# A change to a kernel

A Trainium2 kernel in raw Bass. Each change is traced through the code before it is run; then its result is given, and at the end why.

## The inputs

From the reference program:

~~~python
D_MODEL = 2048
BATCH = 1
SEQ = 256
DEPTH = 1
DEC_BATCH = 8
DEC_SEQ = 1
PAST_LEN = 1024
PAGE_SIZE = 128
N_HEADS = 8
HEAD_DIM = 64
V_DIM = 2 * HEAD_DIM
ATTN_QK = N_HEADS * 2 * HEAD_DIM
ATTN_WIDTH = N_HEADS * V_DIM
D_CONV = 1024
CONV_WIDTH = 3
D_FF = 5632
ROPE_THETA = 500000.0
ROT_DIM = HEAD_DIM // 4
Q_BLOCK = 128
LN_EPS = 1e-5
NEG_INF = -1e30
DEEPNORM_ALPHA = (2.0 * DEPTH) ** 0.25
DEEPNORM_BETA = (8.0 * DEPTH) ** -0.25
SPLIT_SIZES = (ATTN_QK, ATTN_QK, ATTN_WIDTH, D_CONV, D_CONV, D_CONV, D_MODEL, D_MODEL)
SPLIT_OFFSETS = [int(o) for o in np.cumsum(SPLIT_SIZES)[:-1]]
D_IN = int(sum(SPLIT_SIZES))
kernel_name = 'hybrid_diffattn_shortconv_macaron_deepnorm_step'
_drawn_inputs = setup_inputs
def setup_inputs(seed: int = 0) -> dict:
    key = jax.random.key(seed)
    ks = jax.random.split(key, 24)
    n_pages = PAST_LEN // PAGE_SIZE
    n_used = DEC_BATCH * n_pages
    n_pool = n_used + (n_used + 3) // 4
    def nrm(k, shape, scale):
        return jax.random.normal(k, shape, jnp.float32) * scale
    return {
        'x_prompt': nrm(ks[0], (BATCH, SEQ, D_MODEL), 1.0),
        'x_sample': nrm(ks[1], (DEC_BATCH, DEC_SEQ, D_MODEL), 1.0),
        'cache_k': nrm(ks[2], (DEPTH, n_pool, PAGE_SIZE, N_HEADS, V_DIM), 1.0),
        'cache_v': nrm(ks[3], (DEPTH, n_pool, PAGE_SIZE, N_HEADS, V_DIM), 1.0),
        'state_conv': nrm(ks[4], (DEPTH, DEC_BATCH, CONV_WIDTH - 1, D_CONV), 1.0),
        'page_table': jax.random.permutation(ks[5], n_pool)[:n_used].reshape(DEC_BATCH, n_pages).astype(jnp.int32),
        'ln_g': 1.0 + nrm(ks[6], (DEPTH, 3, D_MODEL), 0.02),
        'ln_b': nrm(ks[7], (DEPTH, 3, D_MODEL), 0.02),
        'ffn1_w_gate': nrm(ks[8], (DEPTH, D_MODEL, D_FF), D_MODEL ** -0.5),
        'ffn1_w_up': nrm(ks[9], (DEPTH, D_MODEL, D_FF), D_MODEL ** -0.5),
        'ffn1_w_down': nrm(ks[10], (DEPTH, D_FF, D_MODEL), D_FF ** -0.5 * DEEPNORM_BETA),
        'w_in': nrm(ks[11], (DEPTH, D_MODEL, D_IN), D_MODEL ** -0.5),
        'conv_w': nrm(ks[12], (DEPTH, CONV_WIDTH, D_CONV), CONV_WIDTH ** -0.5),
        'lambda_q1': nrm(ks[13], (DEPTH, HEAD_DIM), 0.1),
        'lambda_k1': nrm(ks[14], (DEPTH, HEAD_DIM), 0.1),
        'lambda_q2': nrm(ks[15], (DEPTH, HEAD_DIM), 0.1),
        'lambda_k2': nrm(ks[16], (DEPTH, HEAD_DIM), 0.1),
        'subln_g': 1.0 + nrm(ks[17], (DEPTH, V_DIM), 0.02),
        'w_attn_out': nrm(ks[18], (DEPTH, ATTN_WIDTH, D_MODEL), ATTN_WIDTH ** -0.5 * DEEPNORM_BETA),
        'w_conv_out': nrm(ks[19], (DEPTH, D_CONV, D_MODEL), D_CONV ** -0.5 * DEEPNORM_BETA),
        'w_o': nrm(ks[20], (DEPTH, D_MODEL, D_MODEL), D_MODEL ** -0.5 * DEEPNORM_BETA),
        'ffn2_w_gate': nrm(ks[21], (DEPTH, D_MODEL, D_FF), D_MODEL ** -0.5),
        'ffn2_w_up': nrm(ks[22], (DEPTH, D_MODEL, D_FF), D_MODEL ** -0.5),
        'ffn2_w_down': nrm(ks[23], (DEPTH, D_FF, D_MODEL), D_FF ** -0.5 * DEEPNORM_BETA),
    }
def setup_inputs(seed=0):
    import zlib
    import numpy as np
    out = dict(_drawn_inputs(seed))
    spreads = {}
    factors = {'lambda_q1': 7.841, 'lambda_k1': 8.0, 'lambda_q2': 7.725, 'lambda_k2': 8.0, 'subln_g': 8.0}
    for name, (base, spread) in spreads.items():
        noise = np.random.default_rng([zlib.crc32(name.encode()), seed]).standard_normal(out[name].shape)
        drawn = base * np.exp(spread * noise) if base else spread * noise
        out[name] = __import__('jax').numpy.asarray(drawn.astype(out[name].dtype))
    for name, factor in factors.items():
        out[name] = (out[name] * factor).astype(out[name].dtype)
    return out
~~~

## The kernel

This version passes the check below. Parts that the changes do not touch are left out, as marked.

~~~python
from contextlib import ExitStack, contextmanager
import numpy as np
import concourse.bass as bass
from concourse import mybir
ALU = mybir.AluOpType
ACT = mybir.ActivationFunctionType
F32 = mybir.dt.float32
F32R = mybir.dt.float32r
I32 = mybir.dt.int32
AX = mybir.AxisListType.X
P = 128
D = 2048
T = 256
B = 8
N = T + B
F = 5632
HEADS, HD, VD = 8, 64, 128
DC = 1024
PAGE, PAGES = 128, 8
DT, FT, AT = D // P, F // P, DC // P
KC, MC = 2, 4
RING = 4
LEAD = 3
WC = MC * P
ALPHA = 2.0 ** 0.25
LN_EPS = 1e-5
NORMS = 3
LAMBDA_INIT = 0.8 - 0.6
SCALE = HD ** -0.5
NEG = -1e30
ROT = 8
SLOTS = PAGES + 1
PT = 2
QUARTERS = 4
class Count:
    def __init__(self, n=0):
        self.n, self.term = n, 0
    def __call__(self, ahead=0):
        return self.term + (self.n + ahead)
    def add(self, by=1):
        self.n += by
        return self()
@contextmanager
def loop(eng, times, *steps):
    with eng.Fori(0, times) as i:
        starts = [c.n for c, _ in steps]
        for c, s in steps:
            c.term = i * s
        yield i
        for (c, s), n in zip(steps, starts):
            assert c.n == n + s, (c.n, n, s)
    for (c, s), n in zip(steps, starts):
        c.term, c.n = 0, n + times * s
class Progress:
    def __init__(self):
        self.split = Count()
        self.landed = [Count() for _ in range(RING)]
        self.tiles = Count()
        self.chunks = Count(RING)
        self.out = [Count(MC), Count(MC)]
    def steps(self, chunks):
        return ((self.split, 2 * chunks), *((slot, 16 * 2 * chunks // RING) for slot in self.landed),
                (self.tiles, 2 * (MC - 1)), (self.chunks, 2 * chunks), (self.out[0], MC), (self.out[1], MC))
    def skip_panel(self, banks, chunks):
        self.tiles.add(MC - 1)
        self.chunks.add(chunks)
        self.out[banks].add(MC)
def program(nc, a, out):
    with ExitStack() as ctx:
        def sem(name):
            return ctx.enter_context(nc.semaphore(name))
        top = nc.sbuf_base
        end = nc.sbuf_usable_end
        def at(name, shape, dt=F32, offset=None):
            nonlocal top
            size = int(np.prod(shape[1:])) * 4
            if offset is None:
                top = -(-top // 32) * 32
                offset, top = top, top + size
            assert offset + size <= end, (name, offset, size, end)
            return nc.alloc_sbuf_tensor_at(name, shape, dt, offset=offset)
        TILE = N * 4
        x_at = (top + 31) // 32 * 32
        x_hi = at("x_hi", [P, DT, N], F32R)
        x_lo = at("x_lo", [P, DT, N], F32R)
        y = at("y", [P, DT, N], F32, x_at)
        y_norm = at("y_norm", [P, DT, N], F32, x_at + DT * TILE)
# ... lines 88 to 93 left out
        ln_g = at("ln_g", [P, 3, DT])
        ln_b = at("ln_b", [P, 3, DT])
# ... lines 96 to 108 left out
        mean = at("mean", [P, N])
        mean_sq = at("mean_sq", [P, N])
        rstd = at("rstd", [P, N])
        eps = at("eps", [P, 2])
        warm = at("warm", [P, 1])
# ... lines 114 to 167 left out
        ps = ctx.enter_context(nc.psum_tensor("ps", [P, 8, 512], F32))
# ... lines 169 to 171 left out
        xs_in = sem("xs_in")
        made = sem("made")
        w_landed = [sem(f"w_landed{i}") for i in range(RING)]
        w_hi_ready = sem("w_hi_ready")
        w_lo_ready = sem("w_lo_ready")
        w_used = sem("w_used")
        tile_done = sem("tile_done")
        out_of = [sem("out_of_banks0"), sem("out_of_banks1")]
        x_hi_ready = sem("x_hi_ready")
        x_ready = sem("x_ready")
        h_hi_ready = sem("h_hi_ready")
        h_ready = sem("h_ready")
        dve_step = sem("dve_step")
        lam_prod_ready = sem("lam_prod_ready")
        lam_sum = sem("lam_sum")
        lam_exp = sem("lam_exp")
        ln_first = sem("ln_first")
        ln_first_sum = sem("ln_first_sum")
        ln_shifted = sem("ln_shifted")
        ln_squared = sem("ln_squared")
        ln_partial = sem("ln_partial")
        ln_sums = sem("ln_sums")
        ln_var = sem("ln_var")
        ln_std = sem("ln_std")
        ln_scaled = sem("ln_scaled")
        ln_out = sem("ln_out")
        turned = sem("turned")
        tok_ready = sem("tok_ready")
# ... lines 200 to 250 left out
        q_scratch = nc.dram_tensor("q_scratch", [B, DC], F32, kind="Internal").ap()
        block = ctx.enter_context(nc.Block())
        K_CH, H_CH, A_CH = DT // KC, FT // KC, AT // KC
        FFN_PAIRS = F // WC
        OUT_PAIRS = D // WC // 2
        C_PAIRS = 3 * DC // (2 * WC)
        G_PAIRS = 2 * D // (2 * WC)
        CONSTS, MADE = 16 * 7, 8
        NORM_AFTER = 3, 5
        V_TURN, K_BACK, FIRST_HEAD, HEAD_CH = 1, 5, 7, 5
        VALUE_PANELS = [K_CH, K_CH, A_CH, A_CH]
        PAGES_AFTER = {K_CH: (3, 3, 2, 2, 2, 2, 2, 0), A_CH: (6, 5, 5, 0)}
        TURN_EVEN = {K_CH: 3, A_CH: 2}
        def through_page(chunks, k):
            c = next(c for c in range(chunks) if sum(PAGES_AFTER[chunks][:c + 1]) >= k)
            return c + 1 + k
        def sums_bank(b):
            return 4 * (1 - b // 2 % 2) + (2 if b % 2 == 0 else 0)
        HEAD_NORM = 3
        def at_head(h):
            return FIRST_HEAD + HEAD_CH * h
# ... lines 272 to 274 left out
        def _(sp):
            n = Count()
            pages = Count()
            def chunk(w, k0, col):
                sp.wait_ge(w_lo_ready, n.add())
                s = (n.n - 1) % RING
                src = w[k0 * P:(k0 + KC) * P, bass.ds(col, WC)].rearrange("(k p) n -> p k n", p=P)
                sp.dma_start(w_raw[:, s], src).then_inc(w_landed[s], 16)
            def ffn(gate, up, down):
                with loop(sp, FFN_PAIRS, (n, 2 * K_CH)) as i:
                    for w in (gate, up):
                        for c in range(K_CH):
                            chunk(w, KC * c, i * WC)
                out_proj(down, H_CH)
            def out_pair(w, chunks, i, part=slice(None)):
                for p, c in [(p, c) for p in range(2) for c in range(chunks)][part]:
                    chunk(w, KC * c, i * (2 * WC) + p * WC)
            def out_proj(w, chunks):
                with loop(sp, OUT_PAIRS, (n, 2 * chunks)) as i:
                    out_pair(w, chunks, i)
            def page_numbers(seq):
                return nc.values_load_multi_w_load_instructions(
                    page_ids[0:1, bass.ds(seq * PAGES, PAGES)], engines=[mybir.EngineType.SP],
                    min_val=0, max_val=a["cache_k"].shape[1] - 1)[1]
            def page(cache, p, dst):
                return sp.dma_start(dst, cache[0, bass.ds(p, 1)].rearrange("a k h e -> (a k) (h e)"))
            def w_in_panel(i, p, after=None):
                for c in range(K_CH):
                    chunk(a["w_in"][0], KC * c, i * (2 * WC) + p * WC)
                    if after is not None:
                        after(c)
            def k_page(seq_ids, j, slot, free):
                sp.wait_ge(k_free, free)
                page(a["cache_k"], seq_ids[j], k_slots[slot]).then_inc(k_landed[slot], 16)
            def w_in_pair(i, seq):
                ids = page_numbers(seq)
                for p in range(2):
                    def keys(c):
                        if c % 2 == 1:
                            j = (p * K_CH + c) // 2
                            k_page(ids, j, j % 2, pages.add())
                    w_in_panel(i, p, keys)
# ... lines 317 to 323 left out
            def keys(c):
                if c == 0:
                    return
                for j in (c - 1,) if c < 2 * K_CH - 1 else (c - 1, c):
                    if j % PAGES == 0:
                        seq_ids[:] = page_numbers(j // PAGES)
                    pages.add()
                    k_page(seq_ids, j % PAGES, j % 4, max(j - 1, 1))
# ... lines 332 to 335 left out
            def v_page(number):
                sp.wait_ge(w_lo_ready, n.add())
                s = (n.n - 1) % RING
                page(a["cache_v"], number, w_raw[:, s].rearrange("p k n -> p (k n)")).then_inc(w_landed[s], 16)
            out_pair(a["w_conv_out"][0], A_CH, 0)
            for p, chunks in enumerate(VALUE_PANELS):
                ids = []
                for c in range(chunks):
                    if chunks == K_CH:
                        chunk(a["w_in"][0], KC * c, (2 + C_PAIRS + G_PAIRS) * (2 * WC) + p * WC)
                    else:
                        chunk(a["w_conv_out"][0], KC * c, 2 * WC + (p - 2) * WC)
                    done = sum(PAGES_AFTER[chunks][:c])
                    for k in range(done, done + PAGES_AFTER[chunks][c]):
                        if k % PAGES == 0:
                            ids = page_numbers(2 * p + k // PAGES)
                        v_page(ids[k % PAGES])
            out_proj(a["w_attn_out"][0], A_CH)
            out_proj(a["w_o"][0], K_CH)
            ffn(a["ffn2_w_gate"][0], a["ffn2_w_up"][0], a["ffn2_w_down"][0])
            y_out = out["y_t"].rearrange("(t p) n -> p t n", p=P)
            for i in range(0, DT, MC):
                sp.wait_ge(ln_out, 2 * DT // KC + (i + MC) // KC)
                sp.dma_start(y_out[:, i:i + MC], y_norm[:, i:i + MC]).then_inc(y_stored, 16)
            sp.wait_ge(y_stored, 16 * DT // MC)
            sp.wait_ge(kv_stored, 16 * 4)
            sp.wait_ge(conv_stored, 16 * 2)
        @block.gpsimd
        def _(pool):
            nc.gpsimd.memset(ones[:], 1.0).then_inc(made, 1)
            nc.gpsimd.memset(ident[:], 0.0).then_inc(made, 1)
            nc.gpsimd.memset(mask[:], 0.0).then_inc(made, 1)
            nc.gpsimd.memset(eps[:, 0:1], LN_EPS / ALPHA ** 2).then_inc(made, 1)
            nc.gpsimd.memset(eps[:, 1:2], LN_EPS).then_inc(made, 1)
            pool.wait_ge(made, 5)
            nc.gpsimd.affine_select(out=ident[:], in_=ident[:], compare_op=ALU.not_equal, fill=1.0, base=0,
                                    pattern=[[-1, P]], channel_multiplier=1).then_inc(made, 1)
            for j in (0, 2):
                nc.gpsimd.affine_select(out=mask[:, j], in_=mask[:, j], compare_op=ALU.is_ge, fill=NEG, base=0,
                                        pattern=[[-1, P]], channel_multiplier=1).then_inc(made, 1)
            pool.dma_start(page_ids[:], a["page_table"]).then_inc(page_ids_in, 16)
            for dst, src in ((ln_g, "ln_g"), (ln_b, "ln_b"), (conv_w, "conv_w"), (conv_state, "state_conv"),
                             (rope_cs, "rope"), (subln, "subln_g"), (lam_in, "lambdas")):
                pool.dma_start(dst[:], a[src]).then_inc(const_in, 16)
            pool.wait_ge(q_kept, 1)
            pool.dma_start(q_scratch, q_s[:]).then_inc(q_stored, 16)
            pool.wait_ge(q_stored, 16)
            for b in range(B):
                pool.dma_start(q_bcast[:, b], q_scratch[b:b + 1].broadcast_to([P, DC])).then_inc(qb_landed, 16)
            pool.wait_ge(qb_landed, 16 * B)
            for page in range(B * PAGES):
                if page < 2 * PAGES:
                    slot, uses = page % 4, page // 4 + 1
                else:
                    slot, uses = page % 2, 2 * PAGES // 4 + (page - 2 * PAGES) // 2 + 1
                pool.wait_ge(k_landed[slot], 16 * uses)
                keys = k_slots[slot]
                nc.gpsimd.tensor_tensor(keys, keys, q_bcast[:, page // PAGES], ALU.mult).then_inc(k_mult, 1)
        @block.tensor
        def _(pe):
            n = Count()
            uses = [Count(), Count()]
            def panel(banks, hi, lo, chunks, after=None, ready=None):
                for c in range(chunks):
                    if after is not None and c > 0:
                        after(c - 1)
                    pe.wait_ge(w_lo_ready, n.add() + RING)
                    s = (n.n - 1) % RING
                    if ready is not None:
                        pe.wait_ge(*ready(c))
                    for m in range(MC):
# ... lines 407 to 421 left out
            def pairs(times, hi, lo, chunks, ready=None):
                with loop(pe, times, (n, 2 * chunks), (uses[0], MC), (uses[1], MC)):
                    for banks in range(2):
                        panel(banks, hi, lo, chunks, ready=ready if banks == 0 else None)
            def x_split(base):
                return lambda c: (x_ready, base + c + 1)
            def pair(hi, lo, chunks, ready=None):
                for banks in range(2):
                    panel(banks, hi, lo, chunks, ready=ready if banks == 0 else None)
            def ffn(k, ready, norm):
                pairs(FFN_PAIRS, x_hi, x_lo, K_CH, x_split(ready))
                pe.wait_ge(h_ready, 1 + FFN_PAIRS * k)
                out_and_norm(norm, h_hi, h_lo, H_CH)
            def banks_free():
                for banks in range(2):
                    pe.wait_ge(out_of[banks], uses[banks](MC))
            def all_features(bank, x, start, stop):
                return nc.tensor.matmul(ps[:, bank, 0:N], ones[:], x, start=start, stop=stop)
            def out_and_norm(k, hi, lo, chunks, ready=None):
                pairs(OUT_PAIRS - 1, hi, lo, chunks, ready)
                def first_tiles(c):
                    if c == NORM_AFTER[0]:
                        pe.wait_ge(ln_first, k)
                        all_features(4, one_sum[:], True, True).then_inc(ln_first_sum, 1)
                def most_tiles(c):
                    if c == NORM_AFTER[1]:
                        pe.wait_ge(ln_partial, k)
                        all_features(0, one_sum[:], True, False)
                        all_features(1, sq_sum[:], True, False)
# ... lines 451 to 460 left out
            def to_tokens(z, j):
                w = P if j < PT else B
                bank = 4 + 2 * j if j < PT else (0 if z is z_v else 2)
                for t in range(AT):
                    mm = nc.tensor.transpose(ps[0:w, bank + t // 4, (t % 4) * P:(t % 4 + 1) * P],
                                             z[:, t, j * P:j * P + w], ident[:])
                mm.then_inc(turned, 1)
            def from_tokens():
                for h in range(HEADS):
                    for j in range(PT):
                        mm = nc.tensor.transpose(ps[:, 4 + h // 2, (h % 2) * T + j * P:(h % 2) * T + (j + 1) * P],
                                                 qk_tok[:, j, h * VD:(h + 1) * VD], ident[:])
                mm.then_inc(back, 1)
            pe.sem_inc(w_used, RING)
            for banks in range(2):
                pe.sem_inc(out_of[banks], MC)
            pe.wait_ge(made, MADE)
            ffn(1, 0, 1)
            pair(x_hi, x_lo, K_CH, ready=x_split(DT // KC))
# ... lines 480 to 483 left out
            def q_back(c):
                if c == 3:
                    pe.wait_ge(roped, 1)
                    from_tokens()
                if c == 5:
                    pe.wait_ge(back_ready, 1)
                    pe.wait_ge(lam_prod_ready, 2)
                    nc.tensor.matmul(ps[:, 7, 0:2], ones[0:HD, :], lam_prod[:], start=True, stop=True).then_inc(lam_sum, 1)
# ... lines 492 to 501 left out
            def prompt_scores(h):
                if h == 0:
                    pe.wait_ge(back_ready, 2)
                else:
                    pe.wait_ge(sc_masked, 2 * h)
                for c in range(2):
                    q, k = z_q[c * HD:(c + 1) * HD, h], z_k[c * HD:(c + 1) * HD, h]
                    nc.tensor.matmul(ps[:, 4 + c, 0:P], q[:, 0:P], k[:, 0:P], start=True, stop=True)
                    mm = nc.tensor.matmul(ps[:, 4 + c, P:3 * P], q[:, P:T], k[:, 0:T], start=True, stop=True)
                mm.then_inc(sc_done, 1)
            def turn_attention(h):
                pe.wait_ge(at_ready, h + 1)
                if h >= 1:
                    pe.wait_ge(att_ready, h)
                for b in range(3):
                    mm = nc.tensor.transpose(ps[:, 6, b * P:(b + 1) * P], attn[:, b], ident[:])
                mm.then_inc(at_turned, 1)
            def prompt_values(h):
                pe.wait_ge(att_ready, h + 1)
                if h >= 1:
                    pe.wait_ge(o_ready, h)
                v = v_tok[:, :, h * VD:(h + 1) * VD]
                nc.tensor.matmul(ps[:, 7, 0:P], v[:, 0], attn_t[:, 0], start=True, stop=True)
                nc.tensor.matmul(ps[:, 7, P:T], v[:, 0], attn_t[:, 1], start=True, stop=False)
                nc.tensor.matmul(ps[:, 7, P:T], v[:, 1], attn_t[:, 2], start=False, stop=True).then_inc(pv_done, 1)
# ... lines 527 to 547 left out
                def head_squares(c):
                    if c == HEAD_NORM:
                        pe.wait_ge(out_of[1], uses[1](MC))
                        pe.wait_ge(o_square, i + 1)
                        nc.tensor.matmul(ps[:, 4], ones[:], o_sqp[:].rearrange("p h n -> p (h n)"),
                                         start=True, stop=True).then_inc(o_sumsq, 1)
# ... lines 554 to 557 left out
            def softmax(c):
                if c == 1:
                    pe.wait_ge(out_of[1], uses[1](MC))
                    pe.wait_ge(ss_max1, 1)
                    nc.tensor.transpose(ps[:, 7, 0:P], s_max[:], ident[:]).then_inc(ss_turned, 1)
                if c == A_CH - 1:
                    pe.wait_ge(ss_diag, 1)
                    nc.tensor.matmul(ps[:, 7, 0:P], ones[:], s_diag[:], start=True, stop=True).then_inc(ss_bcast, 1)
                    pe.wait_ge(ss_shift, 1)
            def softmax_sums(c):
                if c == 2:
                    pe.wait_ge(out_of[0], uses[0](MC))
                    pe.wait_ge(ss_sums, 1)
                    nc.tensor.matmul(ps[:, 0, 0:P], ones[:], s_max[:], start=True, stop=True).then_inc(ss_den, 1)
# ... lines 572 to 574 left out
            def by_head(b, seqs=1):
                place = ps[:, 7 - 4 * (b // 2 % 2), b * HEADS:(b + seqs) * HEADS]
                return place.rearrange("p (b h) -> p b h", b=seqs)
            def page_values(b, j):
                pe.wait_ge(w_lo_ready, n.add() + RING)
                s = (n.n - 1) % RING
                bank = sums_bank(b)
                for w in (w_hi, w_lo):
                    for c in range(KC):
                        mm = nc.tensor.matmul(ps[0:2 * HEADS, bank + c], s_weights[:, b, j].rearrange("p c h -> p (c h)"),
                                              w[:, s, c], start=(j == 0 and w is w_hi), stop=(j == PAGES - 1 and w is w_lo))
                mm.then_inc(w_used, 1)
            def turn_seq(b):
                pe.wait_ge(seq_out, b + 1)
                if b % 2 == 0:
                    for h in range(HEADS):
                        nc.tensor.matmul(by_head(b, 2)[:, :, h], v_s[:, h * VD:(h + 1) * VD],
                                         s_attn[0:B, b:b + 2, PAGES, h],
                                         start=(h == 0), stop=False, skip_group_check=True)
                for h in range(HEADS):
                    mm = nc.tensor.matmul(by_head(b)[:, 0, h:h + 1], s_sums[:, h * VD:(h + 1) * VD], own_head[:, h:h + 1],
                                          start=False, stop=True, skip_group_check=True)
                mm.then_inc(seq_turned, 1)
# ... lines 598 to 625 left out
        def _(sc):
            at_ = Progress()
            n, out_n = at_.split, at_.out
            panels_h = Count()
            def split_hi(times):
                for _ in range(times):
                    s = n.n % RING
                    sc.wait_ge(w_used, n(1))
                    sc.wait_ge(w_landed[s], at_.landed[s].add(16))
                    n.add()
                    nc.scalar.activation(w_hi[:, s], w_raw[:, s], ACT.Copy).then_inc(w_hi_ready, 1)
            def take_out(banks, chunks, func, dst):
                at_.chunks.add(chunks)
                for m in range(MC):
                    if m < MC - 1:
                        sc.wait_ge(tile_done, at_.tiles.add())
                    else:
                        sc.wait_ge(w_used, at_.chunks())
                    nc.scalar.activation(dst(m), ps[:, 4 * banks + m, 0:N], func).then_inc(out_of[banks], 1)
                    out_n[banks].add()
            def ffn(norm):
                with loop(sc, FFN_PAIRS, *at_.steps(K_CH), (panels_h, 1)) as i:
                    split_hi(K_CH - 1)
                    sc.wait_ge(h_ready, panels_h(1))
                    take_out(0, K_CH, ACT.Silu, lambda m: hid[:, m])
                    split_hi(K_CH + 1)
                    at_.skip_panel(1, K_CH)
                    sc.wait_ge(out_of[1], out_n[1]())
                    nc.scalar.activation(h_hi[:, bass.ds(i * MC, MC)], hid[:], ACT.Copy).then_inc(h_hi_ready, 1)
                    panels_h.add()
                out_and_norm(norm, H_CH)
            def only_split(times, chunks):
                with loop(sc, times, *at_.steps(chunks)):
                    split_hi(2 * chunks)
                    at_.skip_panel(0, chunks)
                    at_.skip_panel(1, chunks)
            def square(tiles):
                nc.scalar.activation(y_norm[:, tiles], y[:, tiles], ACT.Square).then_inc(ln_squared, 1)
            def out_and_norm(k, chunks):
                only_split(OUT_PAIRS - 1, chunks)
                ends = [chunks, chunks - (LEAD if k == NORMS else 0)]
                split_hi(2 * LEAD)
                sc.wait_ge(ln_shifted, 2 * k - 1)
                square(slice(0, 2 * MC))
                nc.scalar.activation(warm[:], eps[:, 1:2], ACT.Sqrt)
                split_hi(ends[0] - 2 * LEAD + 2)
                sc.wait_ge(ln_shifted, 2 * k)
                square(slice(2 * MC, 3 * MC))
                split_hi(ends[1] - 2)
                at_.skip_panel(0, chunks)
                at_.skip_panel(1, chunks)
                for m in range(MC):
                    sc.wait_ge(out_of[1], out_n[1](m + 1 - MC))
                    square(slice(DT - MC + m, DT - MC + m + 1))
                sc.wait_ge(ln_var, k)
                nc.scalar.activation(rstd[:], mean_sq[:], ACT.Sqrt, bias=eps[:, 0:1]).then_inc(ln_std, 1)
                for i in range(DT // KC):
                    sc.wait_ge(ln_scaled, (k - 1) * DT // KC + i + 1)
                    for t in range(KC * i, KC * (i + 1)):
                        g, b = ln_g[:, k - 1, t:t + 1], ln_b[:, k - 1, t:t + 1]
                        ins = nc.scalar.activation(y_norm[:, t], y[:, t], ACT.Identity, bias=b, scale=g)
                        if k < NORMS:
                            ins = nc.scalar.activation(x_hi[:, t], y[:, t], ACT.Identity, bias=b, scale=g)
                    ins.then_inc(ln_out, 1)
            def z_pair(tile, func=ACT.Copy):
                for banks in range(2):
                    split_hi(K_CH)
                    take_out(banks, K_CH, func, lambda m: tile(MC * banks + m))
            def tokens(dst, j, bank):
                k = tokens.n = tokens.n + 1
                sc.wait_ge(turned, k)
                w = P if j < PT else B
                nc.scalar.activation(dst, ps[0:w, bank:bank + 2].rearrange("p b n -> p (b n)"), ACT.Copy).then_inc(tok_ready, 1)
            tokens.n = 0
            def turned_back(k, z):
                sc.wait_ge(back, k)
                nc.scalar.activation(z[:, :, 0:T], ps[:, 4:8].rearrange("p b (h t) -> p (b h) t", h=2),
                                     ACT.Copy).then_inc(back_ready, 1)
            x_prompt = a["x_prompt_t"].rearrange("(t p) n -> p t n", p=P)
            quarters = [slice(i, i + DT // QUARTERS) for i in range(0, DT, DT // QUARTERS)]
            for i, q in enumerate(quarters):
                sc.dma_start(y_norm[:, q, 0:T], x_prompt[:, q]).then_inc(x_in[i], 16)
                if i == 0:
                    sc.dma_start(y_norm[:, :, T:N], a["x_sample_t"].rearrange("(t p) n -> p t n", p=P)).then_inc(xs_in, 16)
            for i, q in enumerate(quarters):
                sc.wait_ge(x_in[i], 16)
                if i == 0:
                    sc.wait_ge(xs_in, 16)
                nc.scalar.activation(x_hi[:, q], y_norm[:, q], ACT.Copy).then_inc(x_hi_ready, 1)
                if i < LEAD:
                    split_hi(1)
            sc.wait_ge(made, MADE)
            sc.wait_ge(const_in, CONSTS)
            ffn(norm=1)
            z_pair(lambda m: z_q[:, m])
            tokens(qk_tok[0:B, 2], 2, 2)
            tokens(qk_tok[:, 0], 0, 4)
            tokens(qk_tok[:, 1], 1, 6)
            split_hi(4)
            turned_back(1, z_q)
            split_hi(2)
            sc.wait_ge(lam_sum, 1)
            nc.scalar.activation(lam[:, 0:2], ps[:, 7, 0:2], ACT.Exp).then_inc(lam_exp, 1)
            split_hi(K_CH - 6)
            take_out(0, K_CH, ACT.Copy, lambda m: z_k[:, m])
            split_hi(K_CH)
            take_out(1, K_CH, ACT.Copy, lambda m: z_k[:, MC + m])
            z_pair(lambda m: z_v[:, m])
# ... lines 734 to 739 left out
            def prompt_exp(h):
                sc.wait_ge(sc_max, h + 1)
                for c in range(2):
                    for j in range(2):
                        blocks = prob[:, c, 0:1] if j == 0 else prob[:, c, 1:3]
                        i = 2 * c + j
                        nc.scalar.activation(blocks, blocks, ACT.Exp, bias=stats[:, 4 + i:5 + i],
                                             accum_out=stats[:, 8 + i:9 + i]).then_inc(sc_exp, 1)
            def attention_turned(h):
                sc.wait_ge(at_turned, h + 1)
                if h >= 1:
                    sc.wait_ge(pv_done, h)
                nc.scalar.activation(attn_t[:], ps[:, 6, 0:3 * P].rearrange("p (b q) -> p b q", b=3),
                                     ACT.Copy).then_inc(att_ready, 1)
            def prompt_out(h):
                sc.wait_ge(pv_done, h + 1)
                nc.scalar.activation(o_all[:, h, 0:T], ps[:, 7, 0:T], ACT.Copy).then_inc(o_ready, 1)
            z_all = z_c[:].rearrange("p c t n -> p (c t) n")
            for x in range(LEAD, 2 * C_PAIRS * K_CH + LEAD):
# ... lines 759 to 762 left out
                if x == K_BACK + LEAD:
                    turned_back(2, z_k)
                    sc.wait_ge(tok_ready, 9)
                    for dst, src in (("k_prompt", qk_tok[:, 0:PT]), ("v_prompt", v_tok[:])):
                        sc.dma_start(out[dst].rearrange("(j p) e -> p j e", p=P), src).then_inc(kv_stored, 16)
                    for dst, src in (("k_sample", qk_tok[0:B, 2]), ("v_sample", v_s[:])):
                        sc.dma_start(out[dst], src).then_inc(kv_stored, 16)
                for h in range(HEADS):
                    if x == at_head(h) + HEAD_CH - 1 + LEAD:
# ... lines 772 to 784 left out
            def head_norm(i):
                nc.scalar.activation(o_sqp[:], o_all[:, bass.ds(i * 2, 2), 0:T], ACT.Square).then_inc(o_square, 1)
                split_hi(HEAD_NORM + 1)
                sc.wait_ge(o_sumsq, i + 1)
                nc.scalar.activation(o_sqp[:].rearrange("p h n -> p (h n)"), ps[:, 4], ACT.Sqrt,
                                     bias=eps[:, 1:2], scale=1.0 / VD).then_inc(o_std, 1)
                split_hi(K_CH - (HEAD_NORM + 1))
            sc.wait_ge(o_ready, HEADS)
# ... lines 793 to 808 left out
            sc.wait_ge(ss_shift, 1)
            nc.scalar.activation(scores[:], scores[:], ACT.Exp, scale=SCALE).then_inc(ss_exp, 1)
            sc.wait_ge(o_normed, G_PAIRS - 1)
            nc.scalar.activation(o_sqp[:], o_all[:, HEADS - 2:HEADS, 0:T], ACT.Square).then_inc(o_square, 1)
# ... lines 813 to 818 left out
            def sums_out(b):
                sc.wait_ge(w_used, at_.chunks(through_page(chunks, PAGES * (b % 2 + 1))))
                if b > 0:
                    sc.wait_ge(seq_turned, b)
                bank = sums_bank(b)
                nc.scalar.activation(s_sums[:], ps[0:2 * HEADS, bank:bank + KC].rearrange("p c n -> p (c n)"),
                                     ACT.Copy).then_inc(seq_out, 1)
            for p, chunks in enumerate(VALUE_PANELS):
# ... lines 827 to 829 left out
                if p == 0:
                    split_hi(2)
                    sc.wait_ge(o_sumsq, G_PAIRS)
                    nc.scalar.activation(o_sqp[:].rearrange("p h n -> p (h n)"), ps[:, 6], ACT.Sqrt,
                                         bias=eps[:, 1:2], scale=1.0 / VD).then_inc(o_std, 1)
                split_hi(odd - even - (2 if p == 0 else 0))
                sums_out(2 * p + 1)
# ... lines 837 to 845 left out
            nc.scalar.activation(o_sqs[:], ps[:, 0, 0:B * HEADS], ACT.Sqrt,
                                 bias=eps[:, 1:2], scale=1.0 / VD).then_inc(o_std, 1)
            sc.wait_ge(o_scaled, 1)
            for t in range(0, AT, KC):
# ... lines 850 to 862 left out
        def _(v):
# ... lines 864 to 867 left out
            V = nc.vector
            def then(ins):
                ins.then_inc(dve_step, 1)
                v.wait_ge(dve_step, own.add())
            def split_lo(times, page=None):
                for _ in range(times):
                    s = n.n % RING
                    if page is not None and n.n % 2 == 1:
                        page()
                    v.wait_ge(w_hi_ready, n.add())
                    at_.landed[s].add(16)
                    V.tensor_tensor(w_lo[:, s], w_raw[:, s], w_hi[:, s].bitcast(F32), ALU.subtract).then_inc(w_lo_ready, 1)
            def wait_tile(m, chunks):
                if m == 0:
                    at_.chunks.add(chunks)
                if m < MC - 1:
                    v.wait_ge(tile_done, at_.tiles.add())
                else:
                    v.wait_ge(w_used, at_.chunks())
            def residual(t0, shifted=False):
                part = y[:, bass.ds(t0, MC)]
                then(V.tensor_tensor(part, x_hi[:, bass.ds(t0, MC)].bitcast(F32),
                                     x_lo[:, bass.ds(t0, MC)].bitcast(F32), ALU.add))
                if shifted:
                    then(V.tensor_tensor(part, part, over_tiles(shift[:], MC), ALU.subtract))
            def residual_panel(banks, chunks, t0, factor):
                for m in range(MC):
                    wait_tile(m, chunks)
                    tile = y[:, bass.ds(t0 + m, 1)].rearrange("p a n -> p (a n)")
                    V.scalar_tensor_tensor(tile, ps[:, 4 * banks + m, 0:N], factor, tile,
                                           ALU.mult, ALU.add).then_inc(out_of[banks], 1)
                    out_n[banks].add()
            def over_tiles(x, tiles):
                return x.rearrange("p (a n) -> p a n", a=1).broadcast_to([P, tiles, N])
            def sum_tiles(dst, src):
                return V.tensor_reduce(dst[:], src.rearrange("p t n -> p n t"), AX, ALU.add)
            def out_and_norm(k, chunks, factor):
# ... lines 905 to 913 left out
                sum_tiles(one_sum, y[:, first]).then_inc(ln_first, 1)
                split_lo(LEAD)
                v.wait_ge(ln_first_sum, k)
                then(V.tensor_scalar(shift[:], ps[:, 4, 0:N], 1.0 / (2 * MC * P), None, ALU.mult))
                V.tensor_tensor(y[:, first], y[:, first], over_tiles(shift[:], 2 * MC), ALU.subtract).then_inc(ln_shifted, 1)
                split_lo(chunks - 1 - LEAD)
                residual(2 * MC, shifted=True)
                residual_panel(0, chunks, 2 * MC, factor)
# ... lines 922 to 926 left out
                v.wait_ge(ln_squared, 6 * k - MC)
                sum_tiles(sq_sum, y_norm[:, most]).then_inc(ln_partial, 1)
                residual(3 * MC, shifted=True)
                split_lo(chunks - 3 - (LEAD - 1 if k == NORMS else 0))
                residual_panel(1, chunks, 3 * MC, factor)
                if k < NORMS:
                    split_lo(1)
                v.wait_ge(ln_sums, 2 * k - 1)
                then(V.tensor_scalar(mean[:], ps[:, 0, 0:N], 1.0 / D, None, ALU.mult))
                then(V.tensor_tensor(mean_sq[:], mean[:], mean[:], ALU.mult))
                v.wait_ge(ln_sums, 2 * k)
                V.scalar_tensor_tensor(mean_sq[:], ps[:, 1, 0:N], 1.0 / D, mean_sq[:], ALU.mult,
                                       ALU.subtract).then_inc(ln_var, 1)
                v.wait_ge(ln_std, k)
                then(V.reciprocal(rstd[:], rstd[:]))
                def low_part(i):
                    two = slice(KC * i, KC * (i + 1))
                    v.wait_ge(ln_out, (k - 1) * DT // KC + i + 1)
                    V.tensor_tensor(x_lo[:, two], y_norm[:, two], x_hi[:, two].bitcast(F32), ALU.subtract).then_inc(x_ready, 1)
                for i in range(DT // KC):
                    two = y[:, KC * i:KC * (i + 1)]
                    then(V.tensor_tensor(two, two, over_tiles(mean[:], KC), ALU.subtract))
                    V.tensor_tensor(two, two, over_tiles(rstd[:], KC), ALU.mult).then_inc(ln_scaled, 1)
                    if k < NORMS and i > 0:
                        low_part(i - 1)
                if k < NORMS:
                    low_part(DT // KC - 1)
            def ffn(norm):
                with loop(v, FFN_PAIRS, *at_.steps(K_CH), (panels_h, 1)) as i:
                    split_lo(2 * K_CH - 1)
                    at_.skip_panel(0, K_CH)
                    for m in range(MC):
                        v.wait_ge(out_of[0], out_n[0](m + 1 - MC))
                        wait_tile(m, K_CH)
                        V.tensor_tensor(hid[:, m], hid[:, m], ps[:, MC + m, 0:N], ALU.mult).then_inc(out_of[1], 1)
                    out_n[1].add(MC)
                    split_lo(1)
                    v.wait_ge(h_hi_ready, panels_h.add())
                    V.tensor_tensor(h_lo[:, bass.ds(i * MC, MC)], hid[:],
                                    h_hi[:, bass.ds(i * MC, MC)].bitcast(F32), ALU.subtract).then_inc(h_ready, 1)
                out_and_norm(norm, H_CH, 0.5 / ALPHA)
            def z_pair(page=None):
                split_lo(2 * K_CH, page)
                at_.skip_panel(0, K_CH)
                at_.skip_panel(1, K_CH)
            k_turn = Count()
            def page_scores(seq):
                def one():
                    j = k_turn.n % PAGES
                    keys = k_slots[k_turn.n % 4 if k_turn.n < 2 * PAGES else j % 2]
                    v.wait_ge(k_mult, k_turn.add())
                    dst = scores_flat[:, bass.ds(seq * (SLOTS * 16) + j * 16, 16)]
                    V.tensor_reduce(dst, keys.rearrange("p (g d) -> p g d", d=HD), AX, ALU.add).then_inc(k_free, 1)
                return one
            scores_flat = scores[:].rearrange("p b s c -> p (b s c)")
            def rope():
                for rows, j0, j1 in ((P, 0, PT), (B, PT, PT + 1)):
# ... lines 984 to 990 left out
                    V.tensor_tensor(t[1], x2, sin, ALU.mult)
                    V.tensor_tensor(t[2], x2, cos, ALU.mult)
                    then(V.tensor_tensor(t[3], x1, sin, ALU.mult))
                    V.tensor_tensor(x1, t[0], t[1], ALU.subtract)
                    ins = V.tensor_tensor(x2, t[2], t[3], ALU.add)
                    if j0 == 0:
                        then(ins)
                ins.then_inc(roped, 1)
            v.sem_inc(w_lo_ready, RING)
            v.sem_inc(k_free, 2)
            v.sem_inc(h_ready, 1)
            for i in range(QUARTERS):
                v.wait_ge(x_hi_ready, i + 1)
                q = slice(DT // QUARTERS * i, DT // QUARTERS * (i + 1))
                V.tensor_tensor(x_lo[:, q], y_norm[:, q], x_hi[:, q].bitcast(F32), ALU.subtract
                                ).then_inc(x_ready, DT // QUARTERS // KC)
                if i < LEAD:
                    split_lo(1)
            v.wait_ge(const_in, CONSTS)
            v.wait_ge(made, MADE)
            for c in range(2):
                V.tensor_tensor(lam_prod[:, c:c + 1], lam_in[:, 2 * c:2 * c + 1], lam_in[:, 2 * c + 1:2 * c + 2],
                                ALU.mult).then_inc(lam_prod_ready, 1)
            V.tensor_scalar(neg_eye[:], ident[0:B, 0:B], -NEG, NEG, ALU.mult, ALU.add)
            then(V.tensor_scalar(subln[:], subln[:], 1.0 - LAMBDA_INIT, None, ALU.mult))
            ffn(norm=1)
            z_pair()
            v.wait_ge(tok_ready, 3)
            rope()
            v.wait_ge(roped, 1)
            V.tensor_copy(q_s[:], qk_tok[0:B, PT]).then_inc(q_kept, 1)
            z_pair()
            v.wait_ge(lam_exp, 1)
            then(V.tensor_tensor(lam[:, 2:3], lam[:, 1:2], lam[:, 0:1], ALU.subtract))
            then(V.tensor_scalar(lam[:, 2:3], lam[:, 2:3], -LAMBDA_INIT, None, ALU.add))
            for x in range(LEAD, 2 * K_CH + LEAD):
                split_lo(1)
                while k_turn.n < min(x, 2 * PAGES):
# ... lines 1029 to 1059 left out
            def prompt_attn(h):
# ... lines 1061 to 1069 left out
                for j, b in parts:
                    ins = V.scalar_tensor_tensor(attn[:, b].rearrange("p b k -> p (b k)"),
                                                 prob[:, 1, b].rearrange("p b k -> p (b k)"),
                                                 stats[:, 14 + j:15 + j],
                                                 attn[:, b].rearrange("p b k -> p (b k)"), ALU.mult, ALU.add)
                ins.then_inc(at_ready, 1)
            chunks_c = 2 * C_PAIRS * K_CH
            for x in range(LEAD + 2, chunks_c + LEAD):
# ... lines 1078 to 1088 left out
            def head_norm(i, page):
                v.wait_ge(o_std, i + 1)
                for j in range(2):
                    then(V.reciprocal(o_sqp[:, j], o_sqp[:, j]))
                    o = o_all[:, bass.ds(i * 2 + j, 1), 0:T].rearrange("p a n -> p (a n)")
                    ins = V.scalar_tensor_tensor(o, o, subln[:], o_sqp[:, j], ALU.mult, ALU.mult)
                    if j == 1:
                        ins.then_inc(o_normed, 1)
                    split_lo(1, page)
            page = page_scores(2 + C_PAIRS)
# ... lines 1099 to 1127 left out
            v.wait_ge(conv_stored, 16 * 2)
            V.tensor_tensor(yc_lo[:], conv_o, yc_hi[:].bitcast(F32), ALU.subtract).then_inc(yc_ready, 1)
            with loop(v, G_PAIRS - 2, *at_.steps(K_CH), (k_turn, PAGES), (own, 2)) as i:
                page = page_scores(i + (3 + C_PAIRS))
# ... lines 1132 to 1136 left out
            def gate_tile(c, t):
                return sig[:, c, bass.ds(t, 1)].rearrange("p a n -> p (a n)")
            for banks in range(2):
                v.wait_ge(out_of[banks], out_n[banks]())
            def conv_gated(banks, t0, chunks):
                for m in range(MC):
                    wait_tile(m, chunks)
                    g = sig[:, 1, t0 + m]
                    V.tensor_tensor(g, g, ps[:, 4 * banks + m, 0:N], ALU.mult).then_inc(out_of[banks], 1)
                    out_n[banks].add()
# ... lines 1147 to 1154 left out
            top_score = ps[:, 7, 0:P].rearrange("p (b a c) -> p b a c", b=B, a=1).broadcast_to([P, B, SLOTS, 16])
            V.tensor_tensor(scores[:], scores[:], top_score, ALU.subtract).then_inc(ss_shift, 1)
            conv_gated(0, 0, A_CH)
            split_lo(1)
# ... lines 1159 to 1174 left out
            V.tensor_tensor(s_weights[:, :, :, 1], s_attn[:, :, 0:PAGES], s_weights[:, :, :, 0].bitcast(F32),
                            ALU.subtract).then_inc(pv_weights, 1)
            conv_gated(1, MC, A_CH)
            def seqs_result(p):
                v.wait_ge(seq_turned, 2 * (p + 1))
                b = 2 * p
                V.tensor_copy(o_all[:, :, T + b:T + b + 2].rearrange("p h b -> p b h"),
                              ps[:, 7 - 4 * (p % 2), b * HEADS:(b + 2) * HEADS].rearrange("p (b h) -> p b h", b=2)
                              ).then_inc(seqs_out, 1)
# ... lines 1184 to 1202 left out
            for t in range(0, AT, KC):
                v.wait_ge(o_hi_ready, t // KC + 1)
                V.tensor_tensor(o_lo[:, t:t + KC], o_all[:, t:t + KC], o_hi[:, t:t + KC].bitcast(F32),
                                ALU.subtract).then_inc(o_split, 1)
            panels_m = Count()
            with loop(v, OUT_PAIRS, *at_.steps(A_CH), (panels_m, 2)) as i:
                for banks in range(2):
# ... lines 1210 to 1219 left out
                    v.wait_ge(m_hi_ready, panels_m.add())
                    V.tensor_tensor(m_lo[:, four], sig[:, 1, four], m_hi[:, four].bitcast(F32), ALU.subtract).then_inc(m_ready, 1)
            out_and_norm(2, K_CH, 1.0 / ALPHA)
            ffn(norm=3)
def rope_tables():
    inv = np.power(np.float32(500000.0), -np.arange(0, 2 * ROT, 2, dtype=np.float32) / np.float32(2 * ROT))
    pos = np.full((P, 3), PAGE * PAGES, np.float32)
    for j in range(PT):
        pos[:, j] = np.arange(j * P, (j + 1) * P)
    ang = (pos[:, :, None] * inv.astype(np.float32)).astype(np.float32)
    return np.stack([np.cos(ang), np.sin(ang)], axis=1).astype(np.float32)
_PLAIN = ["cache_k", "cache_v", "ffn1_w_gate", "ffn1_w_up", "ffn1_w_down", "w_in", "w_attn_out", "w_conv_out",
          "w_o", "ffn2_w_gate", "ffn2_w_up", "ffn2_w_down"]
_OUTS = {"y_t": (D, N), "k_prompt": (T, DC), "v_prompt": (T, DC), "k_sample": (B, DC), "v_sample": (B, DC),
         "conv_prompt_t": (DC, 2), "conv_sample_t": (DC, B, 2)}
def kernel(**inputs):
# ... lines 1236 to 1252 left out
    for name, v in arrays.items():
        v = np.ascontiguousarray(v)
        feed["in_" + name] = v
        args[name] = nc.dram_tensor("in_" + name, v.shape, mybir.dt.from_np(v.dtype), kind="ExternalInput").ap()
    for name, shape in _OUTS.items():
        outs[name] = nc.dram_tensor("out_" + name, shape, F32, kind="ExternalOutput").ap()
# ... lines 1259 to 1269 left out
~~~

## The check

Each version is built for the chip and then run in the instruction-level simulator with its race detector on. The run must end, and the outputs must be finite and agree with the reference within bounds. A version can fail by a data race, a semaphore race, a deadlock, NaN or inf, wrong values, a read of memory that it has not written, or a refusal by the build. The simulator fills memory that was never written with NaN and refuses most reads of bytes that still belong to an earlier tile. The race detector takes semaphore waits and drains, with what follows from them, as order. Queue order serves between TensorE's matmuls and transposes, except in the row-tile case below; on another engine it does not order a compute instruction's write after an earlier compute instruction's read, whatever the distance. It also counts as data races, when nothing orders them, two engines on one PSUM bank and 32-partition quadrant, reads included; two matmuls from different row tiles of one tiling mode into one bank and quadrant; and two Pool instructions in which different Q7 cores both read or both write the same 16 partitions, the cores being counted from each operand's start partition. A wait on an engine's compute instruction covers its earlier compute instructions. Most reads of SBUF or PSUM bytes last written under another tensor's name are refused, padding included.

## Change 1, to the kernel above

~~~diff
--- before.py
+++ after.py
@@ -181,6 +181,7 @@
         x_ready = sem("x_ready")
         h_hi_ready = sem("h_hi_ready")
         h_ready = sem("h_ready")
+        pool_step = sem("pool_step")
         dve_step = sem("dve_step")
         lam_prod_ready = sem("lam_prod_ready")
         lam_sum = sem("lam_sum")
@@ -360,6 +361,15 @@
             sp.wait_ge(y_stored, 16 * DT // MC)
             sp.wait_ge(kv_stored, 16 * 4)
             sp.wait_ge(conv_stored, 16 * 2)
+        def low_part(engine, queue, k, i, step, steps):
+            two = slice(KC * i, KC * (i + 1))
+            queue.wait_ge(ln_out, (k - 1) * DT // KC + i + 1)
+            for t in range(KC * i, KC * (i + 1)):
+                ins = engine.tensor_scalar(y_norm[:, t], y_norm[:, t], ln_g[:, k - 1, t:t + 1], ln_b[:, k - 1, t:t + 1],
+                                           ALU.mult, ALU.add)
+            ins.then_inc(step, 1)
+            queue.wait_ge(step, steps.add())
+            engine.tensor_tensor(x_lo[:, two], y_norm[:, two], x_hi[:, two].bitcast(F32), ALU.subtract).then_inc(x_ready, 1)
         @block.gpsimd
         def _(pool):
             nc.gpsimd.memset(ones[:], 1.0).then_inc(made, 1)
@@ -377,6 +387,10 @@
             for dst, src in ((ln_g, "ln_g"), (ln_b, "ln_b"), (conv_w, "conv_w"), (conv_state, "state_conv"),
                              (rope_cs, "rope"), (subln, "subln_g"), (lam_in, "lambdas")):
                 pool.dma_start(dst[:], a[src]).then_inc(const_in, 16)
+            steps = Count()
+            pool.wait_ge(x_ready, DT // KC + 1)
+            for i in range(1, DT // KC):
+                low_part(nc.gpsimd, pool, 1, i, pool_step, steps)
             pool.wait_ge(q_kept, 1)
             pool.dma_start(q_scratch, q_s[:]).then_inc(q_stored, 16)
             pool.wait_ge(q_stored, 16)
@@ -391,6 +405,9 @@
                 pool.wait_ge(k_landed[slot], 16 * uses)
                 keys = k_slots[slot]
                 nc.gpsimd.tensor_tensor(keys, keys, q_bcast[:, page // PAGES], ALU.mult).then_inc(k_mult, 1)
+            pool.wait_ge(x_ready, 2 * DT // KC + 1)
+            for i in range(1, DT // KC):
+                low_part(nc.gpsimd, pool, 2, i, pool_step, steps)
         @block.tensor
         def _(pe):
             n = Count()
@@ -683,9 +700,8 @@
                     sc.wait_ge(ln_scaled, (k - 1) * DT // KC + i + 1)
                     for t in range(KC * i, KC * (i + 1)):
                         g, b = ln_g[:, k - 1, t:t + 1], ln_b[:, k - 1, t:t + 1]
-                        ins = nc.scalar.activation(y_norm[:, t], y[:, t], ACT.Identity, bias=b, scale=g)
-                        if k < NORMS:
-                            ins = nc.scalar.activation(x_hi[:, t], y[:, t], ACT.Identity, bias=b, scale=g)
+                        dst = x_hi if k < NORMS else y_norm
+                        ins = nc.scalar.activation(dst[:, t], y_norm[:, t], ACT.Identity, bias=b, scale=g)
                     ins.then_inc(ln_out, 1)
             def z_pair(tile, func=ACT.Copy):
                 for banks in range(2):
@@ -707,13 +723,15 @@
                 sc.dma_start(y_norm[:, q, 0:T], x_prompt[:, q]).then_inc(x_in[i], 16)
                 if i == 0:
                     sc.dma_start(y_norm[:, :, T:N], a["x_sample_t"].rearrange("(t p) n -> p t n", p=P)).then_inc(xs_in, 16)
+            sc.wait_ge(made, 5)
+            nc.scalar.activation(warm[:], eps[:, 1:2], ACT.Silu)
             for i, q in enumerate(quarters):
+                if i < LEAD:
+                    split_hi(1)
                 sc.wait_ge(x_in[i], 16)
                 if i == 0:
                     sc.wait_ge(xs_in, 16)
                 nc.scalar.activation(x_hi[:, q], y_norm[:, q], ACT.Copy).then_inc(x_hi_ready, 1)
-                if i < LEAD:
-                    split_hi(1)
             sc.wait_ge(made, MADE)
             sc.wait_ge(const_in, CONSTS)
             ffn(norm=1)
@@ -939,18 +957,12 @@
                                        ALU.subtract).then_inc(ln_var, 1)
                 v.wait_ge(ln_std, k)
                 then(V.reciprocal(rstd[:], rstd[:]))
-                def low_part(i):
+                for i in range(DT // KC):
                     two = slice(KC * i, KC * (i + 1))
-                    v.wait_ge(ln_out, (k - 1) * DT // KC + i + 1)
-                    V.tensor_tensor(x_lo[:, two], y_norm[:, two], x_hi[:, two].bitcast(F32), ALU.subtract).then_inc(x_ready, 1)
-                for i in range(DT // KC):
-                    two = y[:, KC * i:KC * (i + 1)]
-                    then(V.tensor_tensor(two, two, over_tiles(mean[:], KC), ALU.subtract))
-                    V.tensor_tensor(two, two, over_tiles(rstd[:], KC), ALU.mult).then_inc(ln_scaled, 1)
-                    if k < NORMS and i > 0:
-                        low_part(i - 1)
-                if k < NORMS:
-                    low_part(DT // KC - 1)
+                    then(V.tensor_tensor(y[:, two], y[:, two], over_tiles(mean[:], KC), ALU.subtract))
+                    V.tensor_tensor(y_norm[:, two], y[:, two], over_tiles(rstd[:], KC), ALU.mult).then_inc(ln_scaled, 1)
+                    if k < NORMS and i == 1:
+                        low_part(V, v, k, 0, dve_step, own)
             def ffn(norm):
                 with loop(v, FFN_PAIRS, *at_.steps(K_CH), (panels_h, 1)) as i:
                     split_lo(2 * K_CH - 1)
@@ -1000,12 +1012,12 @@
             v.sem_inc(k_free, 2)
             v.sem_inc(h_ready, 1)
             for i in range(QUARTERS):
+                if i < LEAD:
+                    split_lo(1)
                 v.wait_ge(x_hi_ready, i + 1)
                 q = slice(DT // QUARTERS * i, DT // QUARTERS * (i + 1))
                 V.tensor_tensor(x_lo[:, q], y_norm[:, q], x_hi[:, q].bitcast(F32), ALU.subtract
                                 ).then_inc(x_ready, DT // QUARTERS // KC)
-                if i < LEAD:
-                    split_lo(1)
             v.wait_ge(const_in, CONSTS)
             v.wait_ge(made, MADE)
             for c in range(2):
~~~

### Trace

1. The hunks in order:
   - Hunk 1 adds the semaphore `pool_step`.
   - Hunk 2 adds a shared `low_part(engine, queue, k, i, step, steps)`. It touches `y_norm`, `ln_g`, `ln_b`, `x_hi`, `x_lo`, `ln_out` and `x_ready`.
   - Hunk 3 makes Pool wait `x_ready` >= 9 after the constant DMAs and run parts 1..7 of norm 1.
   - Hunk 4 makes Pool wait `x_ready` >= 17 after the 64 pages and run parts 1..7 of norm 2.
   - Hunk 5 makes ScalarE read `y_norm` instead of `y`, and write only `x_hi` (k < 3) or only `y_norm` (k = 3).
   - Hunk 6 adds a wait `made` >= 5 and a Silu into `warm`, and moves `split_hi(1)` ahead of each quarter.
   - Hunk 7 makes VectorE write the scaled product to `y_norm`, and keeps only part 0 on VectorE, run at i == 1.
   - Hunk 8 moves `split_lo(1)` ahead of each quarter's wait.

2. Memory. `TILE` = 264*4 = 1056 bytes, a multiple of 32, so `x_lo` starts at `x_at + 16*1056`. Hence `y` is exactly `x_hi`'s bytes and `y_norm` exactly `x_lo`'s. For tile t of norm 1 or 2 the new sequence is:
   - VectorE reads `y[t]` and writes `y_norm[t]`.
   - ScalarE reads `y_norm[t]` and writes `x_hi[t]`, over `y[t]`.
   - `low_part` rewrites `y_norm[t]` in place, then writes `x_lo[t]` from `y_norm[t]` and `x_hi[t]`.

   Each read names the last writer's tensor, so the name rule holds. ScalarE's overwrite of `y[t]` follows `sc.wait_ge(ln_scaled, (k - 1) * DT // KC + i + 1)`, whose increment sits on the VectorE instruction that read `y[t]`.

3. Does VectorE's new write to `y_norm` collide with the squares held there? `square` writes `y_norm` six times per norm: tiles 0..7, 8..11, then four single tiles. VectorE's `sum_tiles(sq_sum, y_norm[:, most])` waits `ln_squared` >= 6k-4 and increments `ln_partial`, for which PE waits before its sums. The matmuls that consume the last four squares are in left-out lines. The printed chain is `v.wait_ge(ln_sums, 2 * k)`, then `ln_var`, ScalarE's Sqrt, and `v.wait_ge(ln_std, k)`. ScalarE increments `ln_std` after all its squares, so both its writes and VectorE's sum are ordered. PE's readings are covered as far as `ln_sums` 2k marks the last sum.

4. `low_part` on VectorE, k = 1, i = 0, called at loop i = 1. By then `ln_scaled` is 2. The wait is `ln_out` >= 1, which ScalarE reaches after `ln_scaled` 1, so there is no cycle. Two `tensor_scalar` instructions rewrite tiles 0 and 1. The second increments `dve_step`, and `queue.wait_ge(step, steps.add())` uses `own`, the same count `then` uses. The subtraction then follows both rewrites. VectorE's trip i = 2 afterwards touches tiles 4 and 5 only. `out_and_norm` is called outside the loops, so no loop's step assertion on `own` is disturbed.

5. Pool, first trip (i = 1): wait `ln_out` >= 2, tiles 2 and 3, `pool_step` 1, then `x_ready` 10. Middle (i = 4): `ln_out` >= 5, tiles 8 and 9, `pool_step` 4, `x_ready` 13. Last (i = 7): `ln_out` >= 8, tiles 14 and 15, `pool_step` 7, `x_ready` 16. VectorE's mean and rstd instructions on later tiles share no bytes with these. ScalarE has finished reading the two tiles before its `ln_out` increment. All operands start at partition 0 and span 128, so each Q7 core stays on its own partitions, and the `pool_step` wait orders the read-after-write as the Trainium skill's "GPSIMD Engine Reference" asks.

6. Pool never waits `const_in`, yet reads `ln_g` and `ln_b`. Are those loads ordered? Pool waits `x_ready` >= 9. The quarters give 4 * (16/4/2) = 8, so the ninth increment can only be VectorE's part 0. VectorE ran `v.wait_ge(const_in, CONSTS)` before `ffn(norm=1)`, and 112 is the full count of the seven loads. The order reaches Pool through that increment. The same wait orders Pool behind FFN 1's readings of `x_lo`.

7. `x_ready` now has two incrementing engines. Can one wait be met by different increments? Values 1..9 are VectorE's. Pool adds 10..16 only after seeing 9. VectorE's 17 comes in norm 2. PE's z_q panel, with `x_split(DT // KC)`, waits 9..16, and VectorE's later work waits on PE results such as `tile_done` and `turned` via `tok_ready`, so 17 follows 16. Pool's second block waits 17 and then gives 18..24. Its `ln_out` waits are 10..16, from `(k-1)*8+i+1`, and `pool_step` continues 8..14. FFN 2's call to `ffn` on PE is left out; its waits on 17..24 have a matching total of 24. No double meeting appears.

8. Could norm 2's rewrite of these bytes precede Pool's accesses from norm 1? VectorE's `residual` reads `x_lo` and overwrites `x_hi` as `y`. It comes after PE work that follows PE's wait for `x_ready` 16, hence after Pool's last subtraction. Norm 3 stands the same way behind 24.

9. Deadlock check. Pool's first block depends on VectorE at i = 1 and ScalarE's eight `ln_out`. ScalarE depends on `ln_scaled` only. Neither needs Pool in that stretch. `q_kept` needs PE's z_q, which needs `x_ready` 16 from Pool, which comes earlier in Pool's queue. The second block comes after 64 page products, whose scores VectorE consumes before norm 2, so Pool is free by then. For k = 3, `k < NORMS` leaves out VectorE's part and Pool has none; SP waits only `ln_out` 18..24.

10. Norm 3 on ScalarE: `dst` is `y_norm` and the input is `y_norm`, exact in-place with the same step. The DMA follows `ln_out`. For k < 3 the removed `y_norm` write is replaced by `low_part`'s rewrite. Separate roundings of the product and sum differ from ScalarE's single fma by about one fp32 ulp, and the difference lands in `x_lo`, so the values stand.

11. Startup. `made` >= 5 needs all five memsets, since Pool itself waits 5 before its sixth increment. `eps[:, 1:2]` is the fifth, so the Silu reads written bytes. The next write of `warm` follows waits on VectorE that depend on later ScalarE increments.

12. Moved splits. PE's `sem_inc(w_used, RING)` and VectorE's `sem_inc(w_lo_ready, RING)` give 4 credits. ScalarE needs `w_used` 1, 2, 3, and SP may load four chunks at once. VectorE waits `w_hi_ready` 1 then `x_hi_ready` 1, the order in which ScalarE produces them. The total stays `LEAD` = 3 on both engines.

13. Operand legality. Every new operand is in SBUF; both pointer scalars are fp32 [P, 1]. Pool touches no PSUM. Pool's subtraction has fp32 inputs and a float32r output, and Pool's `tensor_scalar` takes pointer scalars. The Trainium skill does not say that either form is refused, nor that it is accepted, so a build refusal remains a residual risk. Semaphores grow by one.

14. No fault is established. The riskiest new access is Pool's in-place rewrite of `y_norm` with `ln_g`/`ln_b`. It is closed by `pool.wait_ge(x_ready, DT // KC + 1)` together with `queue.wait_ge(ln_out, (k - 1) * DT // KC + i + 1)`. Behind it rank Pool's float32r output and the left-out PE sums. The forecast is a pass.

Verdict before the run: it passes the check (chance of passing: 82 in 100).

### Result

The version passed the check.

## Why change 1 passed

A near version failed with a semaphore race:

~~~text
SemaphoreRace: Pool (I-2962) increments semaphore 119:x_ready from 9 to 10 and is not ordered after PE (I-5888)'s wait for it >= 9, which can be met by DVE (I-16826) (incremented it to 9) and also by this update: on hardware the wait may pass after either.
~~~

From that version to this one:

~~~diff
--- before.py
+++ after.py
@@ -389,4 +389,5 @@
                 pool.dma_start(dst[:], a[src]).then_inc(const_in, 16)
             steps = Count()
+            pool.wait_ge(x_ready, DT // KC + 1)
             for i in range(1, DT // KC):
                 low_part(nc.gpsimd, pool, 1, i, pool_step, steps)
@@ -405,4 +406,5 @@
                 keys = k_slots[slot]
                 nc.gpsimd.tensor_tensor(keys, keys, q_bcast[:, page // PAGES], ALU.mult).then_inc(k_mult, 1)
+            pool.wait_ge(x_ready, 2 * DT // KC + 1)
             for i in range(1, DT // KC):
                 low_part(nc.gpsimd, pool, 2, i, pool_step, steps)
~~~

`x_ready` now has two incrementing engines, and that is where this change could most easily have broken. The quarters bring it to 4 * 2 = 8 and VectorE's part 0 brings it to 9. Pool's parts 1..7 then bring it to 16.

PE's first wait of the z_q panel, from `x_split(DT // KC)` at c = 0, is for 9. If Pool may increment before VectorE's part 0, either engine can supply the ninth count. PE could then start on tiles 0 and 1 before their `x_lo` is written. The rule, taken from the message, is that a wait must not be able to be met by different increments.

`pool.wait_ge(x_ready, DT // KC + 1)` prevents this: Pool increments only after the count is 9. The near version lacks that line and failed on exactly this: Pool's 9 to 10 against "PE (I-5888)'s wait for it >= 9", which DVE (I-16826) also meets.

`pool.wait_ge(x_ready, 2 * DT // KC + 1)` does the same for 17 in norm 2. The message does not reach that case, so its failure alone is not run.

By the printed code, the first wait also puts Pool's reads of `ln_g` and `ln_b` behind VectorE's `v.wait_ge(const_in, CONSTS)`.

On a chip. No chip run of this version is shown, and a pass in the simulator leaves that open.

The trace in hindsight. The forecast was right. Step 7 decided it: "Pool adds 10..16 only after seeing 9". Step 6 found that the ninth increment can only be VectorE's.

Step 5 is false where it says that the `pool_step` wait orders the read-after-write "as the Trainium skill's "GPSIMD Engine Reference" asks". That page asks for a wait where a different core wrote the partitions. Here all operands start at partition 0, so each core reads what it wrote itself.

Step 3's end rests on left-out sum matmuls and step 7's end on PE's left-out second `ffn` call. The result settles, for this check, step 13's doubts about Pool's `tensor_scalar` with pointer scalars and its float32r output.

To carry over. When part of a semaphore's increments moves to a second engine, check for each waited value that every increment which the wait does not count is ordered after the wait or after the increments that it counts. Here the second engine waits for the first one's count before it adds its own.
